# A change to a kernel

A Trainium2 kernel in raw Bass. Each change is traced through the code before it is run; then its result is given, and at the end why.

## The inputs

From the reference program:

~~~python
D_MODEL = 1024
BATCH = 1
SEQ = 1024
DEPTH = 1
RWKV_HEADS = 8
RWKV_HEAD_DIM = 64
RWKV_DIM = RWKV_HEADS * RWKV_HEAD_DIM
DECAY_LORA = 64
ICLR_LORA = 64
GATE_LORA = 128
RWKV_GN_EPS = 64e-5
FOX_HEADS = 8
FOX_HEAD_DIM = 64
FOX_DIM = FOX_HEADS * FOX_HEAD_DIM
Q_BLOCK = 128
SSM_HEADS = 16
SSM_HEAD_DIM = 64
SSM_DIM = SSM_HEADS * SSM_HEAD_DIM
SSM_GROUPS = 2
SSM_STATE = 128
CONV_WIDTH = 4
SSD_CHUNK = 128
SSM_CONV_DIM = SSM_DIM + 2 * SSM_GROUPS * SSM_STATE
NORM_EPS = 1e-5
N_BRANCHES = 3
RWKV_COLS = 3 * RWKV_DIM + DECAY_LORA + ICLR_LORA + GATE_LORA
FOX_COLS = 3 * FOX_DIM + FOX_HEADS
SSM_COLS = SSM_DIM + SSM_CONV_DIM + SSM_HEADS
GATE_COLS = N_BRANCHES * D_MODEL
OFF_FOX = RWKV_COLS
OFF_SSM = OFF_FOX + FOX_COLS
OFF_GATE = OFF_SSM + SSM_COLS
IN_COLS = OFF_GATE + GATE_COLS
N_EXPERTS = 32
N_EXPERT_GROUPS = 4
EXPERTS_PER_GROUP = N_EXPERTS // N_EXPERT_GROUPS
TOP_K = 2
D_EXPERT = 512
DISPATCH_BLOCK = 128
DEEPNORM_ALPHA = (2 * DEPTH) ** 0.25
~~~

The reference program's inputs, by name, type and shape:

~~~text
x: float32 [1, 1024, 1024]
w_in: float32 [1, 1024, 8984]
rwkv_mu: float32 [1, 1792]
rwkv_w0: float32 [1, 512]
rwkv_w_up: float32 [1, 64, 512]
rwkv_a0: float32 [1, 512]
rwkv_a_up: float32 [1, 64, 512]
rwkv_g_up: float32 [1, 128, 512]
rwkv_k_k: float32 [1, 512]
rwkv_k_a: float32 [1, 512]
rwkv_r_k: float32 [1, 512]
rwkv_gn_g: float32 [1, 512]
rwkv_gn_b: float32 [1, 512]
fox_f_bias: float32 [1, 8]
ssm_conv_w: float32 [1, 4, 1536]
ssm_conv_b: float32 [1, 1536]
ssm_dt_bias: float32 [1, 16]
ssm_a_log: float32 [1, 16]
ssm_d: float32 [1, 16]
ssm_norm_g: float32 [1, 1024]
gate_bias: float32 [1, 3, 1024]
w_br_rwkv: float32 [1, 512, 1024]
w_br_fox: float32 [1, 512, 1024]
w_br_ssm: float32 [1, 1024, 1024]
w_out: float32 [1, 1024, 1024]
ln1_g: float32 [1, 1024]
ln1_b: float32 [1, 1024]
router_w: float32 [1024, 32]
router_bias: float32 [32]
exp_w_gate: float32 [1, 32, 1024, 512]
exp_w_up: float32 [1, 32, 1024, 512]
exp_w_down: float32 [1, 32, 512, 1024]
ln2_g: float32 [1, 1024]
ln2_b: float32 [1, 1024]
~~~

## The kernel

This version passes the check below. Parts that the changes do not touch are left out, as marked.

~~~python
from contextlib import ExitStack
import numpy as np
import concourse.bass as bass
from concourse import mybir
F32 = mybir.dt.float32
F32R = mybir.dt.float32r
BF16 = mybir.dt.bfloat16
I32 = mybir.dt.int32
U32 = mybir.dt.uint32
ALU = mybir.AluOpType
ACT = mybir.ActivationFunctionType
AX = mybir.AxisListType
P = 128
D = 1024
T = 1024
KD = D // P
NT = T // P
HALF = 512
RH, HD = 8, 64
RT = RH * HD // P
FH = 8
SH, SG, SN = 16, 2, 128
ST = SH * HD // P
NCONV = 12
TAPS = 4
E, EG, EPG = 32, 4, 8
DE = 512
FF = DE // P
OVER = 15
N_BLOCKS = E + OVER
N_LISTED = N_BLOCKS + N_BLOCKS % 2
# ... lines 32 to 37 left out
T_Z, T_XBC = 22, 30
T_GATE = 42
N_TILES = 66
GATES_IN_SI = [3 * KD - 2, 3 * KD - 1]
GATES_IN_RI, GATES_IN_RC, GATE_IN_FA, GATE_IN_RO = [KD + 5, KD + 6], [KD + 7], KD + 4, KD + 3
GATES_AHEAD = [GATE_IN_RO, GATE_IN_FA] + GATES_IN_RI + GATES_IN_RC
# ... lines 44 to 50 stand in the diff
MATS = {}
_at = 0
for _name, _n in (("ident", P), ("ones", P), ("before", P), ("before_or_at", P), ("head_ones", P), ("experts", E),
                  ("group_of", E), ("slot0", N_LISTED), ("row0", 16), ("over_ids", 16),
                  ("reset", T)):
    MATS[_name] = _at
# ... lines 57 to 59 left out
def constant_matrices():
    m = np.zeros((P, N_MATS), np.float32)
    i, j = np.arange(P)[:, None], np.arange(P)[None, :]
    def put(name, what):
        m[:, MATS[name]:MATS[name] + what.shape[1]] = what
    put("ident", (i == j) * 1.0)
    put("ones", np.ones((P, P)))
# ... lines 67 to 77 left out
class Chain:
    def __init__(self, eng, sem, per_round=0):
        self.eng, self.sem, self.n, self.base, self.per_round = eng, sem, 0, 0, per_round
    def round(self, i):
        assert self.n in (0, self.per_round) or self.base is None, (self.n, self.per_round)
        self.base, self.n = i * self.per_round, 0
    def __call__(self, ins):
        self.n += 1
        ins.then_inc(self.sem, 1)
        self.eng.wait_ge(self.sem, self.base + self.n)
    def done(self):
        assert self.n == self.per_round, (self.n, self.per_round)
class Space:
# ... lines 91 to 102 left out
    def sb(self, name, shape, dt=F32):
        return self.ctx.enter_context(self.nc.sbuf_tensor(f"{self.stage}_sb_{name}", shape, dt))
    def ps(self, name, shape, dt=F32):
        return self.ctx.enter_context(self.nc.psum_tensor(f"{self.stage}_ps_{name}", shape, dt))
    def sem(self, name):
        self.sems.append(self.nc.alloc_semaphore(f"{self.stage}_{name}"))
        return self.sems[-1]
    def block(self):
        return self.nc.Block(no_gpsimd_drain=True)
def wait_apart(eng, sem, value, stood):
    eng.wait_ge(sem, value)
    eng.sem_inc(stood, 1)
def col(k, name, i=0):
    return k.cols[:, bass.ds(i + COLS[name], 1)]
def mat(k, name, n=P, at=0):
    m, at = (k.rwkv_mats, at - RWKV_MATS) if MATS[name] >= RWKV_MATS else (k.mats, at)
    return m[:, MATS[name] + at:MATS[name] + at + n]
# ... lines 120 to 126 left out
def project_parts(nc, out, w, x, halves=(0, 1)):
# ... lines 128 to 133 left out
def split(eng, high, low, full, rounded, count, done, stood):
    eng.sem_inc(stood, 1)
    eng.tensor_copy(high, full).then_inc(rounded, 1)
    wait_apart(eng, rounded, count, stood)
    eng.tensor_tensor(low, full, high, ALU.subtract).then_inc(done, 1)
class SplitWeights:
    def __init__(self, s, used, k):
        self.full = s.sb("w", [P, KD, P])
        self.high, self.low = [k.next_high, s.sb("w_high", [P, KD, P], F32R)], [k.next_low, s.sb("w_low", [P, KD, P], F32R)]
        self.loaded, self.rounded, self.ready, self.stood = (s.sem(n) for n in (
# ... lines 144 to 161 left out
class HalvedWeights:
    HK = KD // 2
    def __init__(self, s, used, k):
        self.full = s.sb("w", [P, self.HK, P])
        self.high, self.low = [k.next_high, s.sb("w_high", [P, KD, P], F32R)], [k.next_low, s.sb("w_low", [P, KD, P], F32R)]
        self.loaded, self.rounded, self.ready, self.stood = (s.sem(n) for n in (
# ... lines 168 to 189 left out
class UnitWeights:
    HK = KD // 2
    def __init__(self, s, used, k):
        self.full = s.sb("w", [P, self.HK, P])
        self.high, self.low = ([t[:, b * self.HK:(b + 1) * self.HK, :] for b in range(2)] for t in (k.next_high, k.next_low))
        self.loaded, self.rounded, self.ready, self.stood = (s.sem(n) for n in (
# ... lines 196 to 209 left out
BLK = 32
PER_HEAD = P // BLK
def rwkv_inputs(nc, k):
    with Space(nc, "ri") as s:
# ... lines 214 to 226 left out
        ps_x, ps_t = s.ps("x", [P, 2, HALF]), s.ps("t", [P, 2, HALF])
        (up_loaded, ch_out, tok_out, v_out, pairs_out, lb_in, inv_out) = (s.sem(n) for n in (
            "up_loaded", "ch_out", "tok_out", "v_out", "pairs_out", "lb_in", "inv_out"))
        (projected, lora_w, lora_a, norm_sum, bonus_sum, pairs_done, turned, v_turned) = (s.sem(n) for n in (
            "projected", "lora_w", "lora_a", "norm_sum", "bonus_sum", "pairs_done", "turned", "v_turned"))
# ... lines 232 to 261 left out
        with s.block() as block:
# ... lines 263 to 410 left out
                        last = nc.tensor.transpose(by_chunk(out)[:, c, :], src(c), mat(k, "ident"))
# ... lines 412 to 641 left out
            def _(dve):
# ... lines 643 to 712 left out
                for j in range(BLK - 1):
                    below, cols = BLK - 1 - j, j + 1
                    shape = [P, 2, below, cols]
# ... lines 716 to 726 left out
def rwkv_chunks(nc, k):
    with Space(nc, "rc") as s:
# ... lines 729 to 735 left out
        x, xt = ([k.room[:, 5 + 2 * n + b, :].rearrange("p (h t) -> p h t", h=RH) for b in range(2)] for n in range(2))
# ... lines 737 to 742 left out
        ps_l = [s.ps(f"l{n}", [P, HALF]) for n in range(2)]
# ... lines 744 to 752 left out
        zeroed, stood, s_summed = [s.sem(f"zeroed{b}") for b in range(2)], s.sem("stood"), s.sem("s_summed")
# ... lines 754 to 772 left out
        with s.block() as block:
# ... lines 774 to 805 left out
            def _(pe):
                mm = nc.tensor.matmul
# ... lines 808 to 871 left out
                def through(back, n):
                    c, b, first = back
                    if n == 0:
# ... lines 875 to 877 left out
                        for h in range(RH):
                            cols = slice(h * HD, h * HD + HD)
# ... lines 880 to 976 left out
            def _(act):
                copy = nc.scalar.copy
# ... lines 979 to 1008 left out
                def keep_gate(c):
# ... lines 1010 to 1013 left out
                    nc.scalar.activation(gate, ps_g[:, :, :].rearrange("p a b -> p (a b)"), ACT.Sigmoid,
                                         bias=col(k, "gate_bias", g)).then_inc(gate_kept, 1)
# ... lines 1016 to 1035 left out
def rwkv_merge(nc, k):
    with Space(nc, "ro") as s:
        g_up = [s.sb(f"g_up{b}", [P, P]) for b in range(2)]
        yc, sq, sd = ([s.sb(f"{n}{b}", [P, T]) for b in range(2)] for n in ("yc", "sq", "sd"))
        yn = s.sb("yn", [P, T])
        eps = s.sb("eps", [P, 1])
        high_o, low_o = (s.sb(f"{n}_o", [P, RT, T], F32R) for n in ("high", "low"))
        w_b = s.sb("w_b", [P, RT, P])
        high_b, low_b = ([s.sb(f"{m}_b{b}", [P, RT, P], F32R) for b in range(2)] for m in ("high", "low"))
# ... lines 1045 to 1063 left out
        with s.block() as block:
# ... lines 1065 to 1190 left out
            def _(dve):
                nc.vector.memset(eps[:, :], RWKV_EPS).then_inc(eps_set, 1)
                link = Chain(dve, last)
                def center(i):
                    dve.wait_ge(summed, i + 1)
                    if i >= 2:
                        dve.wait_ge(sq_ready, i - 1)
                    nc.vector.scalar_tensor_tensor(yc[i % 2][:, :], flat(ps_m[0]), -1.0 / HD, k.rwkv_oT[:, i, :],
                                                   ALU.mult, ALU.add).then_inc(centered, 1)
# ... lines 1200 to 1232 left out
DT_AT, SMALL, LOW_AT = 32, 48, 64
def fox_project(nc, k):
    with Space(nc, "fp") as s:
# ... lines 1236 to 1240 left out
        qk_high, qk_low = ([s.sb(f"qk_{n}{b}", [P, T], F32R) for b in range(2)] for n in ("high", "low"))
        c_high, c_low = (s.sb(f"c_{n}", [FH, T], F32R) for n in ("high", "low"))
        raw, ab, ln, sums = (k.room[0:SMALL, 6 + n, :] for n in range(4))
        fs, ds = slice(0, FH), slice(DT_AT, SMALL)
        carry, dt = k.room[0:SMALL, 4, :], ab[ds, :]
        bias, a_exp = s.sb("bias", [SMALL, 1]), s.sb("a_exp", [SMALL, 1])
        last_row = k.room[:, 5, KD * SMALL:KD * SMALL + P]
        qk_d = k.fox_qk.rearrange("n (t two) d s -> n t (two d) s", two=2)
        ps = [s.ps(f"t{b}", [P, 2, HALF]) for b in range(2)]
# ... lines 1250 to 1255 left out
        rounded, v_ready, small_ready, cums_stored, stood = (s.sem(n) for n in (
# ... lines 1257 to 1267 left out
        with s.block() as block:
# ... lines 1269 to 1344 left out
            def _(act):
                def keep_high(n):
                    act.wait_ge(projected, n + 3)
                    act.wait_ge(stored[n % 2], 32 * (n // 2) + 32)
                    nc.scalar.activation(qk_high[n % 2][:, :], ps[n % 2][:, :, :].rearrange("p a b -> p (a b)"), ACT.Copy,
                                         scale=HD ** -0.5 if n < pairs else 1.0).then_inc(copied, 1)
# ... lines 1351 to 1391 left out
                v.tensor_copy(last_row[:, :], mat(k, "ident")[:, P - 1:P].to_broadcast([P, P])).then_inc(row_ready, 1)
# ... lines 1393 to 1433 left out
def fox_attend(nc, k):
    with Space(nc, "fa") as s:
        PAIRS, LONG, QW = NT // 2, NT // 2, 32
# ... lines 1437 to 1445 left out
        ps_t, ps_u = s.ps("t", [P, NT, P]), s.ps("u", [P, LONG, P])
# ... lines 1447 to 1472 left out
        with s.block() as block:
# ... lines 1474 to 1492 left out
            def _(pe):
# ... lines 1494 to 1496 left out
                mm = nc.tensor.matmul
# ... lines 1498 to 1520 left out
                        t = nc.tensor.transpose(ps_u[:, j, :], p_short[:, j * P:(j + 1) * P], mat(k, "ident"))
# ... lines 1522 to 1527 left out
                        t = nc.tensor.transpose(ps_t[:, j, :], p_long[:, j * P:(j + 1) * P], mat(k, "ident"))
# ... lines 1529 to 1532 left out
                        t = nc.tensor.transpose(ps_t[:, j, :], p_long[:, j * P:(j + 1) * P], mat(k, "ident"))
# ... lines 1534 to 1571 left out
                        m = nc.tensor.transpose(ps_t[:, (i % 2) * 4 + t, :], o[:, i, t * P:(t + 1) * P], mat(k, "ident"))
                    m.then_inc(o_turned, 1)
            @block.scalar
            def _(act):
# ... lines 1576 to 1579 left out
                nc.scalar.activation(gate, ps_t[:, :, :].rearrange("p c t -> p (c t)"), ACT.Sigmoid,
                                     bias=col(k, "gate_bias", GATE_IN_FA)).then_inc(gate_kept, 1)
# ... lines 1582 to 1636 left out
                v.tensor_copy(eye[:, :], mat(k, "ident")).then_inc(consts, 1)
                v.tensor_scalar(far[:, :], mat(k, "before"), NEG, None, ALU.mult).then_inc(consts, 1)
# ... lines 1639 to 1679 left out
def ssm_inputs(nc, k):
    with Space(nc, "si") as s:
        spare = k.mixer_oT.rearrange("p a t -> p (a t)")
        raw = spare[:, 2 * T:3 * T + 8]
        acc = [spare[:, b * T:(b + 1) * T] for b in range(2)]
        out = [s.sb(f"out{b}", [P, T]) for b in range(2)]
        ps = [s.ps(f"t{b}", [P, 2, HALF]) for b in range(2)]
        ps_t = s.ps("turn", [P, NT, P])
        projected, copied, convolved, silu_done, kept, turned, turn_copied = (s.sem(n) for n in (
# ... lines 1689 to 1700 left out
        with s.block() as block:
# ... lines 1702 to 1719 left out
                        m = nc.tensor.transpose(ps_t[:, c, :], out[b][:, c * P:(c + 1) * P], mat(k, "ident"))
# ... lines 1721 to 1738 left out
            def _(act):
# ... lines 1740 to 1762 left out
                nc.scalar.activation(out[0][:, :], ps[0][:, :, :].rearrange("p a b -> p (a b)"), ACT.Sigmoid,
                                     bias=col(k, "gate_bias", GATES_IN_SI[0])).then_inc(gate_kept, 1)
# ... lines 1765 to 1787 left out
            def _(dve):
# ... lines 1789 to 1804 left out
                    link(nc.vector.tensor_scalar(a, raw[:, 8:8 + T], tap(t, 3), col(k, "conv_b", t), ALU.mult, ALU.add))
# ... lines 1806 to 1809 left out
                def scale(t):
# ... lines 1811 to 1827 left out
def ssm_mix(nc, k):
    PAIRS, PER = SH // 2, ST // SG
    with Space(nc, "sm") as s:
# ... lines 1831 to 1835 left out
        eps, started = s.sb("eps", [P, 1]), s.sb("started", [P, NT, SH])
# ... lines 1837 to 1855 left out
        with s.block() as block:
# ... lines 1857 to 1887 left out
            def _(pe):
                mm = nc.tensor.matmul
# ... lines 1890 to 1935 left out
                def sums(g):
# ... lines 1937 to 1961 left out
            def _(act):
# ... lines 1963 to 1990 left out
                def root(g):
# ... lines 1992 to 2037 left out
            def _(dve):
# ... lines 2039 to 2082 left out
                    v.scalar_tensor_tensor(y(i), y(i), col(k, "ssm_d", i), flat(ps_y), ALU.mult, ALU.add).then_inc(y_taken, 1)
# ... lines 2084 to 2090 left out
                def norm(g, lo, hi):
                    dve.wait_ge(inv_done, g + 1)
                    dve.wait_ge(squared, PER * (g + 1))
                    for j in range(lo, hi):
                        t = PER * g + j
                        v.scalar_tensor_tensor(y(t), y(t), col(k, "norm_g", t), acc[:, :], ALU.mult, ALU.mult).then_inc(normed, 1)
# ... lines 2097 to 2122 left out
def merge_branch(nc, k, n, made):
    n_c, at, o = RT, n * RT, k.mixer_oT
    with Space(nc, f"mg{n}") as s:
        w_b = s.sb("w_b", [P, RT, P])
        high_b, low_b = ([s.sb(f"{m}_b{b}", [P, RT, P], F32R) for b in range(2)] for m in ("high", "low"))
# ... lines 2128 to 2250 left out
def merge_ssm(nc, k):
    gates = [k.mixer_oT[:, c, :] for c in range(RT)] + [k.ssm[:, ST + c, :] for c in range(NCONV - ST)]
    with Space(nc, "mg2") as s:
        term = [k.ssm_zs, k.ssm_acc]
        banks = [s.ps(f"g{b}", [P, 2, HALF]) for b in range(4)]
        ps = banks[2:] + banks[:2]
        (used, gate_kept, o_rounded, o_ready, termed, summed, before_in) = (s.sem(m) for m in (
            "used", "gate_kept", "o_rounded", "o_ready", "termed", "summed", "before_in"))
        y_gated, y_squared, squares_summed, root_done, inv_done, normed, eps_set = (s.sem(m) for m in (
            "y_gated", "y_squared", "squares_summed", "root_done", "inv_done", "normed", "eps_set"))
        PER = ST // SG
        last, eps = k.ssm[:, ST - 1, :], s.sb("eps", [P, 1])
# ... lines 2263 to 2272 left out
        with s.block() as block:
            @block.sync
            def _(sp):
# ... lines 2276 to 2278 left out
                for i in range(KD):
# ... lines 2280 to 2290 left out
                    sp.dma_start(w.full[:, :, :], k.w_br[i, :, 2 * RT:2 * RT + ST, :]).then_inc(w.loaded, 16)
# ... lines 2292 to 2299 left out
            def _(pe):
                pe.sem_inc(used, 2)
                for t in range(n_own):
                    if t >= 4:
                        pe.wait_ge(gate_kept, t - 3)
                    if t == 3:
                        pe.wait_ge(root_done, 1)
# ... lines 2307 to 2319 left out
                            nc.tensor.matmul(ps[3][:, half, :], mat(k, "ones"), k.ssm_acc[:, at], start=True, stop=False)
                            m = nc.tensor.matmul(ps[3][:, half, :], mat(k, "ones"), k.ssm_zs[:, at], start=False, stop=True)
                        m.then_inc(squares_summed, 1)
                for i in range(KD):
# ... lines 2324 to 2329 left out
                    for half in range(2):
                        q = slice(half * HALF, (half + 1) * HALF)
                        for c in range(ST):
                            if i == 0:
                                pe.wait_ge(o_ready, half * ST + c + 1)
# ... lines 2335 to 2340 left out
            def _(act):
# ... lines 2342 to 2349 left out
                nc.scalar.activation(k.ssm_acc[:, :], flat(ps[3]), ACT.Ln, bias=eps[:, :], scale=1.0 / (PER * P)
                                     ).then_inc(root_done, 1)
                act.wait_ge(root_done, 1)
                nc.scalar.activation(k.ssm_acc[:, :], k.ssm_acc[:, :], ACT.Exp, scale=-0.5).then_inc(inv_done, 1)
                for i in range(n_own):
# ... lines 2355 to 2357 left out
                    if i == n_own - 2:
                        act.wait_ge(half_left, 1)
                        act.wait_ge(normed, PER)
                        for half in range(2):
                            if half == 1:
                                act.wait_ge(used, n_own + 2)
                            for c in range(ST):
                                nc.scalar.copy(k.x_high[:, c, tokens[half]], k.ssm[:, c, tokens[half]]).then_inc(o_rounded, 1)
                act.wait_ge(k.w_out_in[0], 16)
                act.wait_ge(o_ready, 2 * ST)
                nc.scalar.copy(k.first_w_high, k.w_out_raw[0]).then_inc(first_w_rounded, 1)
                act.wait_ge(k.w_out_in[1], 16)
                nc.scalar.copy(k.second_w_high, k.w_out_raw[1]).then_inc(second_w_rounded, 1)
                act.wait_ge(second_w_rounded, 1)
            @block.vector
            def _(dve):
                nc.vector.memset(eps[:, :], NORM_EPS).then_inc(eps_set, 1)
                nc.vector.scalar_tensor_tensor(last, last, col(k, "ssm_d", ST - 1), flat(k.last_y), ALU.mult, ALU.add).then_inc(taken, 1)
# ... lines 2376 to 2382 left out
                for t in range(PER, ST):
                    nc.vector.scalar_tensor_tensor(k.ssm[:, t, :], k.ssm[:, t, :], col(k, "norm_g", t), k.ssm_acc[:, :],
                                                   ALU.mult, ALU.mult).then_inc(normed, 1)
                dve.wait_ge(normed, PER)
                for half in range(2):
                    for c in range(ST):
                        dve.wait_ge(o_rounded, half * ST + c + 1)
                        nc.vector.tensor_tensor(k.x_low[:, c, tokens[half]], k.ssm[:, c, tokens[half]],
                                                k.x_high[:, c, tokens[half]], ALU.subtract).then_inc(o_ready, 1)
                dve.wait_ge(before_in, 16)
                for i in range(KD - 1):
# ... lines 2394 to 2404 left out
                    if i == 2:
                        dve.wait_ge(first_w_rounded, 1)
                        nc.vector.tensor_tensor(k.first_w_low, k.w_out_raw[0], k.first_w_high, ALU.subtract).then_inc(first_w_ready, 1)
# ... lines 2408 to 2410 left out
                for half, ready in ((0, (half_done, 1)), (1, (used, n_own + KD + 2))):
# ... lines 2412 to 2417 left out
                    if half == 0:
                        dve.wait_ge(summed, KD - 1)
                        dve.wait_ge(last_summed, 1)
                        dve.wait_ge(first_rounded, 1)
                        nc.vector.tensor_tensor(k.first_low, k.merged[:, :, 0:P], k.first_high, ALU.subtract).then_inc(first_ready, 1)
                dve.wait_ge(last_summed, 2)
                dve.wait_ge(first_ready, 1)
def layer_norm(nc, dve, link, r, out, ln, mv, stats, sd, halves, stood, aggregated, wait_root):
    v = nc.vector
# ... lines 2427 to 2438 stand in the diff
    idx_of, cand, sel, oh1, oh2 = (t[:, lo:hi, :] for t in (*grids, k.sel, *k.chosen))
    best, first, second, g_one, g_best = (t[:, 0:n_t * EG] for t in rows)
    def first_of_max(values, index, n, width, one_hot, value):
        shape = [P, n, width]
        link(v.tensor_reduce(value, values, AX.X, ALU.max))
        link(tt(one_hot, values, value.unsqueeze(2).to_broadcast(shape), ALU.is_lt))
        link(v.scalar_tensor_tensor(one_hot, one_hot, float(P), index, ALU.mult, ALU.add))
        link(v.tensor_reduce(first[:, 0:n], one_hot, AX.X, ALU.min))
        link(tt(one_hot, index, first[:, 0:n].unsqueeze(2).to_broadcast(shape), ALU.is_equal))
# ... lines 2448 to 2451 left out
    link(tt(sel, k.aff[:, lo:hi, :], bias[:, :].unsqueeze(1).to_broadcast([P, n_t, E]), ALU.add))
    first_of_max(by_group(sel), by_group(idx_of), n_t * EG, EPG, by_group(oh1), best)
    link(v.scalar_tensor_tensor(cand, oh1, NEG, sel, ALU.mult, ALU.add))
    first_of_max(by_group(cand), by_group(idx_of), n_t * EG, EPG, by_group(oh2), second)
    link(tt(second, second, best, ALU.add))
    first_of_max(by_tile(second), idx_of[:, :, 0:EG], n_t, EG, by_tile(g_one), g_best[:, 0:n_t])
    of_group = g_one.unsqueeze(2).to_broadcast([P, n_t * EG, EPG])
    link(tt(by_group(oh1), by_group(oh1), of_group, ALU.mult))
    link(tt(by_group(oh2), by_group(oh2), of_group, ALU.mult))
def out_project(nc, k):
    with Space(nc, "op") as s:
        w_raw = k.w_out_raw
        w_high = [k.first_w_high, k.second_w_high] + [s.sb(f"w_high{n}", [P, 2, D], F32R)[:, :, :] for n in (2, 3)]
        w_low = [k.first_w_low] + [s.sb(f"w_low{n}", [P, 2, D], F32R)[:, :, :] for n in (1, 2, 3)]
        high, low = ([first, s.sb(f"{n}1", [P, KD, P], F32R)] for n, first in (("high", k.first_high), ("low", k.first_low)))
        r = [s.sb(f"r{b}", [P, D]) for b in range(2)]
        x1 = [s.sb(f"x1{b}", [P, D]) for b in range(2)]
# ... lines 2469 to 2479 stand in the diff
        x_in = [s.sem(f"x_in{b}") for b in range(2)]
        stored = [s.sem(f"stored{b}") for b in range(2)]
        w_in = k.w_out_in
        w_rounded, w_ready, high_ready, low_ready = (s.sem(n) for n in ("w_rounded", "w_ready", "high_ready", "low_ready"))
        (ln_in, router_in, projected, mixed, aggregated, root_done, x1_ready, turned, turn_copied,
         logits_done, logits_copied, aff_ready, eps_set, last, halves, stood) = (s.sem(n) for n in (
             "ln_in", "router_in", "projected", "mixed", "aggregated", "root_done", "x1_ready", "turned",
             "turn_copied", "logits_done", "logits_copied", "aff_ready", "eps_set", "last",
# ... lines 2488 to 2493 stand in the diff
                    body(2 * i + b, b)
        with s.block() as block:
            @block.sync
            def _(sp):
                for b in range(2):
                    sp.sem_inc(stored[b], 16)
                for n in range(2):
                    sp.dma_start(ln[:, n, :], k.ln1[n:n + 1, :].partition_broadcast(P)).then_inc(ln_in, 16)
                sp.dma_start(w_r[:, :, :], k.router_w).then_inc(router_in, 16)
                sp.dma_start(b_r[:, :], k.router_b.partition_broadcast(P)).then_inc(router_in, 16)
                def load(t, b):
                    sp.dma_start(r[b][:, :], x_rows[bass.ds(t, 1)].rearrange("a p d -> (a p) d")).then_inc(x_in[b], 16)
                def store(t, b):
                    sp.wait_ge(x1_ready, t + 3)
                    sp.dma_start(x1_rows[bass.ds(t, 1)].rearrange("a p d -> (a p) d"), x1[b][:, :]).then_inc(stored[b], 16)
                load(0, 0)
                load(1, 1)
# ... lines 2511 to 2516 stand in the diff
                for b in range(2):
                    sp.wait_ge(stored[b], 16 + 8 * NT)
            @block.gpsimd
            def _(pool):
                def round_off(t, b):
                    pool.wait_ge(projected, t + 1)
                    nc.gpsimd.tensor_copy(high[b][:, :, :], k.merged[:, :, bass.ts(t, P)]).then_inc(high_ready, 1)
                pool.sem_inc(high_ready, 1)
                round_off(1, 1)
                with pool.Fori(1, NT // 2) as i:
# ... lines 2527 to 2529 left out
            def _(pe):
                mm = nc.tensor.matmul
                pe.sem_inc(projected, 2)
                def part(b, h, d):
                    at = slice(h * HALF, (h + 1) * HALF)
                    return times(nc, ps[b][:, h, :], (high[b][:, d, :], low[b][:, d, :]),
                                 (w_high[d // 2][:, d % 2, at], w_low[d // 2][:, d % 2, at]), d == 0, d == KD - 1)
# ... lines 2537 to 2544 left out
                def mix(t, b, halves=(0, 1)):
                    if halves[0] == 0:
                        pe.wait_ge(low_ready, t + 1)
                        pe.wait_ge(mixed, t + 1)
                    for h in halves:
                        for d in range(KD):
                            m = part(b, h, d)
# ... lines 2552 to 2572 stand in the diff
                        turn(2 * i + b - 1, 1 - b)
                        logits(2 * i + b - 2, b)
                mix(NT - 2, 0)
                turn(NT - 3, 1)
                logits(NT - 4, 0)
                logits(NT - 3, 1)
                mix(NT - 1, 1, (0,))
# ... lines 2580 to 2588 stand in the diff
            def _(act):
                act.sem_inc(turn_copied, 2)
                act.sem_inc(logits_copied, 2)
                act.sem_inc(logits_done, 2)
                act.wait_ge(eps_set, 1)
                for n in range(2, KD // 2):
                    act.wait_ge(w_in[n], 16)
# ... lines 2596 to 2616 stand in the diff
                        out_of_psum(2 * i + b - 1, 1 - b)
                        keep_logits(2 * i + b - 2, b)
                out_of_psum(NT - 3, 1)
# ... lines 2620 to 2636 stand in the diff
            def _(dve):
                v = nc.vector
                v.memset(eps[:, :], LN_EPS).then_inc(eps_set, 1)
                dve.sem_inc(mixed, 2)
                dve.sem_inc(x1_ready, 2)
                dve.sem_inc(turned, 2)
                def rest(t, b):
                    dve.wait_ge(high_ready, t + 1)
                    dve.wait_ge(projected, t + 1)
                    v.tensor_tensor(low[b][:, :, :], k.merged[:, :, bass.ts(t, P)], high[b][:, :, :], ALU.subtract
                                    ).then_inc(low_ready, 1)
                dve.sem_inc(low_ready, 1)
                for n in range(1, KD // 2):
                    if n == KD // 2 - 1:
                        rest(1, 1)
# ... lines 2652 to 2657 stand in the diff
                    link.base = t * 3
                    dve.wait_ge(x_in[b], (t - b) * 8 + 16)
                    dve.wait_ge(projected, t + 3)
                    v.scalar_tensor_tensor(r[b][:, :], r[b][:, :], ALPHA, ps[b][:, :, :].rearrange("p a b -> p (a b)"),
                                           ALU.mult, ALU.add).then_inc(mixed, 1)
# ... lines 2663 to 2682 stand in the diff
def route(nc, k):
    with Space(nc, "rt") as s:
        def grid(name):
            return s.sb(name, [P, NT, E])
        eq, pos = (grid(n) for n in ("eq", "pos"))
        oh1, oh2 = k.chosen
        filled = s.sb("filled", [P, E, NT - 1])
        both, upto, before, again = (s.sb(n, [P, E * NT]) for n in ("both", "upto", "before", "again"))
# ... lines 2691 to 2701 left out
        ps_idle, IDLE_PRODUCTS = s.ps("idle", [P, HALF]), 6
# ... lines 2703 to 2705 left out
        with s.block() as block:
            @block.vector
            def _(dve):
                v, link = nc.vector, Chain(dve, last)
# ... lines 2710 to 2715 left out
                tt(before[:, :], upto[:, :], both[:, :], ALU.subtract).then_inc(picked, 1)
# ... lines 2717 to 2719 left out
                link(v.tensor_tensor_scan(iota[:, :], mat(k, "ones"), mat(k, "ones"), -1.0, ALU.mult, ALU.add))
                dve.wait_ge(counted, 1)
                more = [P, E, NT - 1]
                link(tt(filled[:, :, :], ps_count[:, 0:E].unsqueeze(2).to_broadcast(more),
                        mat(k, "slot0", NT - 1, 1).unsqueeze(1).to_broadcast(more), ALU.is_gt))
                link(v.tensor_reduce(over[:, :], filled[:, :, :], AX.X, ALU.add))
                link(v.tensor_tensor_scan(over_end[:, :], one_e[:, :], over[:, :], 0.0, ALU.mult, ALU.add))
                link(tt(over_slot[:, :], over_end[:, :], over[:, :], ALU.subtract))
                link(ts(over_slot[:, :], over_slot[:, :], float(P), float((E - 1) * P), ALU.mult, ALU.add))
                link(tt(over_slot[:, :], over_slot[:, :], mat(k, "slot0", E), ALU.subtract))
                dve.wait_ge(ranked, 1)
                link(ts(pos[:, :, :], ps_rank[:, :, :], float(P), None, ALU.is_ge))
                link(tt(pos[:, :, :], pos[:, :, :], over_slot[:, :].unsqueeze(1).to_broadcast([P, NT, E]), ALU.mult))
# ... lines 2733 to 2741 left out
                shape = [P, NT, N_LISTED]
                for j in range(2):
# ... lines 2744 to 2746 left out
                    tt(at_place[:, j], iota[:, :].unsqueeze(1).to_broadcast([P, NT, P]),
                       place[:, :, j:j + 1].to_broadcast([P, NT, P]), ALU.is_equal).then_inc(listed, 1)
# ... lines 2749 to 2756 left out
            def _(pe):
                mm = nc.tensor.matmul
                pe.wait_ge(picked, 2)
                mm(ps_count[:, 0:E], mat(k, "ones"), by_tile[1][:, NT - 1, :], start=True, stop=True).then_inc(counted, 1)
                mm(ps_rank[:, :, :], mat(k, "before"), by_tile[0], start=True, stop=False)
                pe.wait_ge(picked, 3)
                mm(ps_rank[:, :, :], mat(k, "ones"), by_tile[2], start=False, stop=True).then_inc(ranked, 1)
# ... lines 2764 to 2783 left out
            def _(act):
# ... lines 2785 to 2787 left out
                for part in range(2):
                    for h in range(2):
                        act.wait_ge(k.landing[part][h], 16)
                        nc.scalar.copy(part_half(k.high[part], h), part_half(k.landed[part], h)).then_inc(high_done, 1)
# ... lines 2792 to 2804 left out
def experts(nc, k):
    with Space(nc, "ex") as s:
        high, low = k.high, [s.sb(f"low{n}", [P, KD * DE], F32R) for n in range(3)]
        xb = k.xb
        gate, h = s.sb("gate", [P, DE]), s.sb("h", [P, DE])
        xt = [[s.sb(f"xt{b}{i}", [P, KD, P], F32R) for i in range(2)] for b in range(2)]
# ... lines 2811 to 2817 left out
        of_choice, both = [s.sb(f"of_choice{n}", [P, NT]) for n in range(2)], s.sb("both", [P, NT])
        affinity, summed, shared, over_last = (s.sem(n) for n in ("affinity", "summed", "shared", "over_last"))
# ... lines 2820 to 2892 left out
                        m = nc.tensor.transpose(ps_x[:, c, :], xb[b][:, c::KD], mat(k, "ident"))
# ... lines 2894 to 2910 left out
                        m = nc.tensor.transpose(ps_h[:, c, :], h[:, c::FF], mat(k, "ident"))
# ... lines 2912 to 3085 left out
def overflow_experts(nc, k):
    with Space(nc, "ov") as s:
        w_g, w_u, w_d = s.sb("w_g", [P, KD, DE]), s.sb("w_u", [P, KD, DE]), s.sb("w_d", [P, FF, D])
        xb, idx, row, w_idx = k.xb[0], s.sb("idx", [P, 1], U32), s.sb("row", [P, 1], U32), s.sb("w_idx", [P, 1], U32)
        xt, gate, h, ht = s.sb("xt", [P, KD, P]), s.sb("gate", [P, DE]), s.sb("h", [P, DE]), s.sb("ht", [P, FF, P])
# ... lines 3091 to 3109 left out
        with s.block() as block:
# ... lines 3111 to 3128 left out
            def _(pe):
                mm = nc.tensor.matmul
# ... lines 3131 to 3133 left out
                        m = nc.tensor.transpose(ps_x[:, c, :], xb[:, c::KD], mat(k, "ident"))
# ... lines 3135 to 3142 left out
                        m = nc.tensor.transpose(ps_h[:, c, :], h[:, c::FF], mat(k, "ident"))
# ... lines 3144 to 3170 left out
def combine(nc, k):
    with Space(nc, "cb") as s:
        x1 = [k.landed[n][:, :].rearrange("p (t d) -> p t d", d=D) for n in X1_LANDED]
        ln = k.landed[LAST_DOWN][:, :].rearrange("p (t d) -> p t d", d=D)
# ... lines 3175 to 3177 left out
        total, less, spread, sd = ([s.sb(f"{n}{b}", [P, 1]) for b in range(2)] for n in ("total", "less", "spread", "sd"))
        eps = s.sb("eps", [P, 1])
        ps = [s.ps(f"t{b}", [P, 2, HALF]) for b in range(2)]
        stored = [s.sem(f"stored{b}") for b in range(2)]
        y_in = [s.sem(f"y_in{t}") for t in range(NT)]
        (weights_ready, weighted, summed, mean_ready, squared, root_done, inv_ready, scaled, normed, eps_set) = (s.sem(n) for n in (
            "weights_ready", "weighted", "summed", "mean_ready", "squared", "root_done", "inv_ready", "scaled", "normed", "eps_set"))
        out_rows = k.out.rearrange("a (n p) d -> (a n) p d", p=P)
        IDLE_PRODUCTS = 16
        with s.block() as block:
# ... lines 3188 to 3212 left out
            def _(act):
# ... lines 3214 to 3222 left out
                for t in range(NT):
# ... lines 3224 to 3232 left out
                    nc.scalar.activation(sd[b][:, :], spread[b][:, :], ACT.Sqrt, bias=eps[:, :], scale=1.0 / D
                                         ).then_inc(root_done, 1)
# ... lines 3235 to 3237 left out
            def _(dve):
                v = nc.vector
                v.memset(eps[:, :], LN_EPS).then_inc(eps_set, 1)
# ... lines 3241 to 3250 left out
                def norm(t):
                    b = t % 2
                    dve.wait_ge(squared, t + 1)
                    v.scalar_tensor_tensor(r[b][:, :], r[b][:, :], less[b][:, :], ln[:, 0, :], ALU.add, ALU.mult
                                           ).then_inc(scaled, 1)
                    dve.wait_ge(root_done, t + 1)
                    v.reciprocal(sd[b][:, :], sd[b][:, :]).then_inc(inv_ready, 1)
                    dve.wait_ge(inv_ready, t + 1)
                    dve.wait_ge(scaled, t + 1)
                    if t >= 2:
                        dve.wait_ge(stored[b], 16 * (t // 2))
                    v.scalar_tensor_tensor(res[b][:, :], r[b][:, :], sd[b][:, :], ln[:, 1, :], ALU.mult, ALU.add
                                           ).then_inc(normed, 1)
# ... lines 3264 to 3281 left out
def trunk(nc, aps, stages=None):
    k = Trunk(aps)
    Space.held = []
    with ExitStack() as ctx:
        def sb(name, shape, dt=F32):
            return ctx.enter_context(nc.sbuf_tensor(name, shape, dt))
        k.mats = sb("mats", [P, RWKV_MATS])
        k.cols = sb("cols", [P, N_COLS])
        k.aff, k.sel = sb("aff", [P, NT, E]), sb("sel", [P, NT, E])
# ... lines 3291 to 3296 left out
        room = early.enter_context(nc.sbuf_tensor("room", [P, NCONV - SG, T], F32))
# ... lines 3298 to 3313 left out
        with ExitStack() as mixers:
            def mixer_sb(name, shape, dt=F32):
                return mixers.enter_context(nc.sbuf_tensor(name, shape, dt))
            k.mixer_oT = k.rwkv_oT = k.fox_oT = early.enter_context(
                nc.sbuf_tensor("mixer_oT", [P, RT, T], F32, side="right"))[:, :, :]
# ... lines 3319 to 3336 left out
            k.ssm = ssm_life.enter_context(nc.sbuf_tensor("ssm", [P, NCONV, T], F32, side="right"))
# ... lines 3338 to 3344 left out
            def over_ssm(name, shape, dt=F32):
                return early.enter_context(nc.sbuf_tensor(name, shape, dt, side="right"))[:, :, :]
            over_ssm("ssm_gates", [P, NCONV - ST, T])
# ... lines 3348 to 3354 left out
        with ExitStack() as landing:
            k.xb = [landing.enter_context(nc.sbuf_tensor(f"xb{n}", [P, D], F32)) for n in range(2)]
            k.landed = [landing.enter_context(nc.sbuf_tensor(f"landed{n}", [P, KD * DE], F32)) for n in range(3)]
            k.high = [landing.enter_context(nc.sbuf_tensor(f"high{n}", [P, KD * DE], F32R)) for n in range(3)]
            k.landing = [[landing.enter_context(nc.semaphore(f"landing{n}{h}")) for h in range(2)] for n in range(3)]
# ... lines 3360 to 3363 left out
def lay_out(inputs):
# ... lines 3365 to 3368 left out
    main = np.concatenate([w_in[:, :fox], w_in[:, fox:fox + 1024], w_in[:, ssm:ssm + 1024 + 1536], w_in[:, gate:]], axis=1)
    def tiles(w):
        kk, n = w.shape
        return np.ascontiguousarray(w.reshape(kk // P, P, n // P, P).transpose(2, 1, 0, 3))
    def rows(w):
        return np.ascontiguousarray(w.reshape(w.shape[0] // P, P, w.shape[1]).transpose(1, 0, 2))
    def per_channel(v):
        return v.reshape(-1, P).T
    cols = np.concatenate([
        per_channel(a["rwkv_mu"][0]), per_channel(a["rwkv_w0"][0]), per_channel(a["rwkv_a0"][0]),
# ... lines 3379 to 3385 stand in the diff
        "mats_d": constant_matrices(),
        "cols_d": np.ascontiguousarray(cols),
        "w_tiles": tiles(main),
        "w_fox_v": rows(w_in[:, fox + 1024:fox + 1536]),
        "w_small": rows(np.concatenate([w_in[:, fox + 1536:fox + 1544], np.zeros((D, 24), np.float32),
                                        w_in[:, gate - SH:gate]], axis=1)),
# ... lines 3392 to 3395 left out
        "w_br": np.concatenate([tiles(a["w_br_rwkv"][0]), tiles(a["w_br_fox"][0]), tiles(a["w_br_ssm"][0])], axis=2),
        "w_out": rows(a["w_out"][0]),
        "ln1": np.concatenate([a["ln1_g"], a["ln1_b"]]), "ln2": np.concatenate([a["ln2_g"], a["ln2_b"]]),
# ... lines 3399 to 3402 left out
def kernel(**inputs):
# ... lines 3404 to 3407 left out
    aps = {n: nc.dram_tensor(n, v.shape, mybir.dt.from_np(v.dtype), kind="ExternalInput").ap() for n, v in arrays.items()}
# ... lines 3409 to 3412 left out
~~~

## The check

Each version is built for the chip and then run in the instruction-level simulator with its race detector on. The run must end, and the outputs must be finite and agree with the reference within bounds. A version can fail by a data race, a semaphore race, a deadlock, NaN or inf, wrong values, a read of memory that it has not written, or a refusal by the build. The simulator fills memory that was never written with NaN and refuses most reads of bytes that still belong to an earlier tile. The race detector takes semaphore waits and drains, with what follows from them, as order. Queue order serves between TensorE's matmuls and transposes, except in the row-tile case below; on another engine it does not order a compute instruction's write after an earlier compute instruction's read, whatever the distance. It also counts as data races, when nothing orders them, two engines on one PSUM bank and 32-partition quadrant, reads included; two matmuls from different row tiles of one tiling mode into one bank and quadrant; and two Pool instructions in which different Q7 cores both read or both write the same 16 partitions, the cores being counted from each operand's start partition. A wait on an engine's compute instruction covers its earlier compute instructions. Most reads of SBUF or PSUM bytes last written under another tensor's name are refused, padding included.

## Change 1, to the kernel above

~~~diff
--- before.py
+++ after.py
@@ -44,7 +44,8 @@
 COLS = {}
 _at = 0
 for _name, _n in (("mu", 14), ("w0", RT), ("a0", RT), ("k_k", RT), ("k_a", RT), ("r_k", RT), ("gn_g", RT), ("gn_b", RT),
-                  ("conv_w", TAPS * NCONV), ("conv_b", NCONV), ("ssm_d", ST), ("norm_g", ST), ("gate_bias", 3 * KD)):
+                  ("conv_w", TAPS * NCONV), ("conv_b", NCONV), ("ssm_d", ST), ("norm_g", ST), ("gate_bias", 3 * KD),
+                  ("ln1_g", KD), ("ln1_b", KD)):
     COLS[_name] = _at
     _at += _n
 N_COLS = _at
@@ -2427,12 +2428,12 @@
     link(v.bn_stats(stats[:, 0, :], r[:, 0:HALF]))
     v.bn_stats(stats[:, 1, :], r[:, HALF:D]).then_inc(halves, 1)
     wait_apart(dve, halves, aggregated[2], stood)
-    v.bn_aggr(mv[:, :], stats[:, :, :]).then_inc(*aggregated[:2])
+    v.bn_aggr(mv, stats[:, :, :]).then_inc(*aggregated[:2])
     dve.wait_ge(aggregated[0], aggregated[2])
-    link(v.scalar_tensor_tensor(r[:, :], r[:, :], mv[:, 0:1], ln[:, 0, :], ALU.subtract, ALU.mult))
+    link(v.scalar_tensor_tensor(out, r[:, :], mv[:, 0:1], ln[:, 0, :], ALU.subtract, ALU.mult))
     wait_root()
-    link(v.reciprocal(sd[:, :], sd[:, :]))
-    return v.scalar_tensor_tensor(out, r[:, :], sd[:, :], ln[:, 1, :], ALU.mult, ALU.add)
+    link(v.reciprocal(sd, sd))
+    return v.scalar_tensor_tensor(out, out, sd, ln[:, 1, :], ALU.mult, ALU.add)
 def choose_experts(nc, k, link, bias, grids, rows, lo, hi):
     v, n_t = nc.vector, hi - lo
     tt = v.tensor_tensor
@@ -2469,11 +2470,15 @@
         ln = s.sb("ln", [P, 2, D])
         w_r, b_r = s.sb("w_r", [P, KD, E]), s.sb("b_r", [P, E])
         xt = [s.sb(f"xt{b}", [P, KD, P]) for b in range(2)]
-        stats, mv, sd, eps = s.sb("stats", [P, 2, 6]), s.sb("mv", [P, 2]), s.sb("sd", [P, 1]), s.sb("eps", [P, 1])
+        stats, mv, sd, eps = s.sb("stats", [P, 2, 6]), s.sb("mv", [P, NT, 2]), s.sb("sd", [P, NT]), s.sb("eps", [P, 1])
+        w_g, w_b, w_sums, raw = (s.sb("w_g", [P, KD, E]), s.sb("w_b", [P, KD, E]), s.sb("w_sums", [P, 2, E]),
+                                 s.sb("raw", [P, NT, E]))
+        w_scaled, sums_done, sums_kept, centering, centered = (s.sem(n) for n in (
+            "w_scaled", "sums_done", "sums_kept", "centering", "centered"))
         warm, table_in = s.sb("warm", [P, 1]), s.sem("table_in")
         grids = [s.sb(n, [P, NT, E]) for n in ("idx_of", "cand")]
         rows = [s.sb(n, [P, NT * EG]) for n in ("best", "first", "second", "g_one", "g_best")]
-        picks, IDLE_PRODUCTS = s.sem("picks"), 18
+        picks = s.sem("picks")
         ps = [s.ps(f"t{b}", [P, 2, HALF]) for b in range(2)]
         ps_t = s.ps("turn", [P, KD, P])
         ps_l = [s.ps(f"l{b}", [P, HALF]) for b in range(2)]
@@ -2488,6 +2493,8 @@
              "halves", "stood"))
         x_rows = k.x.rearrange("a (n p) d -> (a n) p d", p=P)
         x1_rows = k.x1_d.rearrange("(n p) d -> n p d", p=P)
+        def of_tile(grid, t):
+            return grid[:, bass.ds(t, 1), :].rearrange("p a e -> p (a e)")
         def tiles(eng, body):
             with eng.Fori(0, NT // 2) as i:
                 for b in range(2):
@@ -2511,6 +2518,7 @@
                 with sp.Fori(0, NT // 2 - 1) as i:
                     for b in range(2):
                         store(2 * i + b, b)
+                        sp.wait_ge(turned, 2 * i + b + 3)
                         load(2 * i + b + 2, b)
                 for b in range(2):
                     store(NT - 2 + b, b)
@@ -2552,21 +2560,27 @@
                     if halves[-1] == 1:
                         m.then_inc(projected, 1)
                 def turn(t, b):
-                    pe.wait_ge(x1_ready, t + 3)
+                    pe.wait_ge(mixed, t + 3)
                     pe.wait_ge(turn_copied, t + 2)
                     for c in range(KD):
-                        m = nc.tensor.transpose(ps_t[:, c, :], x1[b][:, c * P:(c + 1) * P], mat(k, "ident"))
+                        m = nc.tensor.transpose(ps_t[:, c, :], r[b][:, c * P:(c + 1) * P], mat(k, "ident"))
                     m.then_inc(turned, 1)
                 def logits(t, b):
                     pe.wait_ge(turn_copied, t + 3)
                     pe.wait_ge(logits_copied, t + 1)
+                    pe.wait_ge(sums_kept, 1)
                     for c in range(KD):
-                        m = mm(ps_l[b][:, 0:E], xt[b][:, c, :], w_r[:, c, :], start=(c == 0), stop=(c == KD - 1))
+                        m = mm(ps_l[b][:, 0:E], xt[b][:, c, :], w_g[:, c, :], start=(c == 0), stop=(c == KD - 1))
                     m.then_inc(logits_done, 1)
                 first_mix()
                 mix(1, 1)
                 turn(0, 0)
-                pe.wait_ge(router_in, 32)
+                pe.wait_ge(w_scaled, 2)
+                for n, scaled in enumerate((w_g, w_b)):
+                    for c in range(KD):
+                        m = mm(ps_l[0][:, (n + 1) * E:(n + 2) * E], mat(k, "ones"), scaled[:, c, :], start=(c == 0),
+                               stop=(c == KD - 1))
+                m.then_inc(sums_done, 1)
                 with pe.Fori(1, NT // 2 - 1) as i:
                     for b in range(2):
                         mix(2 * i + b, b)
@@ -2580,9 +2594,6 @@
                 turn(NT - 2, 0)
                 mix(NT - 1, 1, (1,))
                 logits(NT - 2, 0)
-                pe.wait_ge(mixed, NT + 1)
-                for n in range(IDLE_PRODUCTS):
-                    mm(ps[0][:, n % 2, :], high[1][:, n % KD, :], w_high[n % 4][:, 0, 0:HALF], start=True, stop=True)
                 turn(NT - 1, 1)
                 logits(NT - 1, 1)
             @block.scalar
@@ -2596,21 +2607,23 @@
                     nc.scalar.copy(w_high[n], w_raw[n]).then_inc(w_rounded, 1)
                 def root(t):
                     act.wait_ge(aggregated, t + 1)
-                    nc.scalar.activation(sd[:, :], mv[:, 1:2], ACT.Sqrt, bias=eps[:, :]).then_inc(root_done, 1)
+                    nc.scalar.activation(sd[:, bass.ds(t, 1)], of_tile(mv, t)[:, 1:2], ACT.Sqrt, bias=eps[:, :]
+                                         ).then_inc(root_done, 1)
                 def out_of_psum(t, b):
                     act.wait_ge(turned, t + 3)
                     act.wait_ge(logits_done, t + 1)
                     nc.scalar.copy(xt[b][:, :, :], ps_t[:, :, :]).then_inc(turn_copied, 1)
                 def keep_logits(t, b):
                     act.wait_ge(logits_done, t + 3)
-                    nc.scalar.copy(k.aff[:, bass.ds(t, 1), :].rearrange("p a e -> p (a e)"), ps_l[b][:, 0:E]
-                                   ).then_inc(logits_copied, 1)
+                    nc.scalar.copy(of_tile(raw, t), ps_l[b][:, 0:E]).then_inc(logits_copied, 1)
                 root(0)
                 root(1)
                 out_of_psum(0, 0)
-                def affinity(t, b):
-                    act.wait_ge(logits_done, t + 3)
-                    nc.scalar.activation(k.aff[:, t, :], ps_l[b][:, 0:E], ACT.Sigmoid).then_inc(aff_ready, 1)
+                act.wait_ge(sums_done, 1)
+                nc.scalar.copy(w_sums[:, :, :].rearrange("p n e -> p (n e)"), ps_l[0][:, E:3 * E]).then_inc(sums_kept, 1)
+                def affinity(t):
+                    act.wait_ge(centered, t - (NT - 2) + 2)
+                    nc.scalar.activation(k.aff[:, t, :], k.aff[:, t, :], ACT.Sigmoid, scale=-1.0).then_inc(aff_ready, 1)
                 with act.Fori(1, NT // 2 - 1) as i:
                     for b in range(2):
                         root(2 * i + b)
@@ -2620,17 +2633,17 @@
                 root(NT - 2)
                 keep_logits(NT - 4, 0)
                 keep_logits(NT - 3, 1)
-                act.wait_ge(logits_copied, NT)
-                nc.scalar.activation(k.aff[:, 0:NT - 2, :], k.aff[:, 0:NT - 2, :], ACT.Sigmoid).then_inc(aff_ready, 1)
+                act.wait_ge(centered, 1)
+                nc.scalar.activation(k.aff[:, 0:NT - 2, :], k.aff[:, 0:NT - 2, :], ACT.Sigmoid, scale=-1.0).then_inc(aff_ready, 1)
                 nc.scalar.activation(warm[:, :], eps[:, :], ACT.Sqrt).then_inc(table_in, 1)
                 out_of_psum(NT - 2, 0)
+                out_of_psum(NT - 1, 1)
                 root(NT - 1)
                 act.wait_ge(root_done, NT)
                 act.wait_ge(table_in, 1)
                 nc.scalar.activation(warm[:, :], eps[:, :], ACT.Sigmoid).then_inc(table_in, 1)
-                affinity(NT - 2, 0)
-                out_of_psum(NT - 1, 1)
-                affinity(NT - 1, 1)
+                affinity(NT - 2)
+                affinity(NT - 1)
                 act.wait_ge(aff_ready, 3)
                 act.wait_ge(table_in, 2)
             @block.vector
@@ -2652,6 +2665,10 @@
                     if n >= 2:
                         dve.wait_ge(w_rounded, n - 1)
                     v.tensor_tensor(w_low[n], w_raw[n], w_high[n], ALU.subtract).then_inc(w_ready, 1)
+                dve.wait_ge(router_in, 32)
+                for n, (scaled, name) in enumerate(((w_g, "ln1_g"), (w_b, "ln1_b"))):
+                    v.tensor_tensor(scaled[:, :, :], w_r[:, :, :], k.cols[:, COLS[name]:COLS[name] + KD].unsqueeze(2).to_broadcast(
+                        [P, KD, E]), ALU.mult).then_inc(w_scaled, 1)
                 dve.wait_ge(ln_in, 32)
                 def norm(t, b):
                     link = Chain(dve, last)
@@ -2663,20 +2680,37 @@
                     dve.wait_ge(mixed, t + 3)
                     dve.wait_ge(stored[b], (t - b) * 8 + 16)
                     dve.wait_ge(turned, t + 1)
-                    layer_norm(nc, dve, link, r[b], x1[b][:, :], ln, mv, stats, sd, halves, stood, (aggregated, 1, t + 1),
+                    layer_norm(nc, dve, link, r[b], x1[b][:, :], ln, of_tile(mv, t), stats, sd[:, bass.ds(t, 1)], halves, stood, (aggregated, 1, t + 1),
                                lambda: dve.wait_ge(root_done, t + 1)).then_inc(x1_ready, 1)
-                with dve.Fori(0, NT // 2 - 1) as i:
-                    for b in range(2):
-                        norm(2 * i + b, b)
-                        rest(2 * i + b + 2, b)
+                for t in range(NT - 2):
+                    norm(t, t % 2)
+                    rest(t + 2, t % 2)
                 picking = Chain(dve, picks)
                 experts = mat(k, "experts", E).unsqueeze(1).to_broadcast([P, NT, E])
                 picking(v.tensor_copy(grids[0][:, :, :], experts))
                 norm(NT - 2, 0)
-                dve.wait_ge(router_in, 32)
+                center = Chain(dve, centering)
+                n_t = NT - 2
+                shape = [P, n_t, E]
+                aff, mean, root = k.aff[:, 0:n_t, :], mv[:, 0:n_t, 0:1].to_broadcast(shape), sd[:, 0:n_t].unsqueeze(2).to_broadcast(shape)
+                sums = [w_sums[:, n, :].unsqueeze(1).to_broadcast(shape) for n in range(2)]
+                dve.wait_ge(sums_kept, 1)
+                center(v.tensor_tensor(aff, sums[0], mean, ALU.mult))
+                dve.wait_ge(logits_copied, NT)
+                center(v.tensor_tensor(aff, aff, raw[:, 0:n_t, :], ALU.subtract))
+                center(v.tensor_tensor(aff, aff, root, ALU.mult))
+                v.tensor_tensor(aff, aff, sums[1], ALU.subtract).then_inc(centered, 1)
+                def center_last(t, b):
+                    dve.wait_ge(logits_done, t + 3)
+                    center(v.scalar_tensor_tensor(k.aff[:, t, :], w_sums[:, 0, :], mv[:, t, 0:1], ps_l[b][:, 0:E],
+                                                  ALU.mult, ALU.subtract))
+                    v.scalar_tensor_tensor(k.aff[:, t, :], k.aff[:, t, :], sd[:, t:t + 1], w_sums[:, 1, :],
+                                           ALU.mult, ALU.subtract).then_inc(centered, 1)
                 dve.wait_ge(aff_ready, 1)
                 choose_experts(nc, k, picking, b_r, grids, rows, 0, NT - 2)
                 norm(NT - 1, 1)
+                center_last(NT - 2, 0)
+                center_last(NT - 1, 1)
                 dve.wait_ge(aff_ready, 3)
                 choose_experts(nc, k, picking, b_r, grids, rows, NT - 2, NT)
 UNUSED = 2 * T
@@ -3379,7 +3413,7 @@
         per_channel(a["rwkv_k_k"][0]), per_channel(a["rwkv_k_a"][0]), per_channel(a["rwkv_r_k"][0]),
         per_channel(a["rwkv_gn_g"][0]), per_channel(a["rwkv_gn_b"][0]), per_channel(a["ssm_conv_w"][0]),
         per_channel(a["ssm_conv_b"][0]), per_channel(np.repeat(a["ssm_d"][0], HD)), per_channel(a["ssm_norm_g"][0]),
-        per_channel(a["gate_bias"][0])], axis=1)
+        per_channel(a["gate_bias"][0]), per_channel(a["ln1_g"][0]), per_channel(a["ln1_b"][0])], axis=1)
     return {
         "x": a["x"],
         "x_t": np.ascontiguousarray(a["x"][0].T.reshape(KD, P, T)),
~~~

### Trace

1. Hunks in order.
 - COLS gains `ln1_g`, `ln1_b` (KD = 8 columns each), so `k.cols` grows 64 B.
 - `layer_norm` takes `mv`, `sd` as APs; the centered product goes to `out`, not `r`.
 - `mv` becomes [P, NT, 2], `sd` [P, NT]; new `w_g`, `w_b`, `w_sums`, `raw`, five semaphores; `IDLE_PRODUCTS` goes.
 - `of_tile` helper. SP waits `turned` before a load.
 - PE turns `r[b]`, multiplies by `w_g`, and sums `w_g`, `w_b` into `ps_l[0]` columns E:3E. The idle products and their `mixed` wait go.
 - ACT: per-tile `sd`, logits to `raw`, `w_sums` copy, sigmoids with scale -1, `out_of_psum(NT - 1, 1)` before `root(NT - 1)`.
 - DVE: scaled weights, unrolled loop, centering of `k.aff`.
 - Host: two arrays appended to `cols`.

2. Is the arithmetic the same function? The logit is sum((r-m)/s*g*w) + sum(b*w) = (raw - m*G)/s + B. The bulk code makes `sums[0]*mean`, minus `raw`, times `root`, minus `sums[1]`: that is -(logit). `scale=-1.0` restores the sign. `center_last` does (G*m - psum), then (aff*sd - B): the same value. `sd` holds the reciprocal because `link(v.reciprocal(sd, sd))` ran for that tile.

3. Do the channel layouts agree? `per_channel` puts v[c*P+p] at [p, c]. The transposes take `r[b][:, c * P:(c + 1) * P]`, so channel c*P+p meets `w_g[p, c]`, the same indexing that `w_r` served with `x1`. The host order (after `gate_bias`) matches COLS. `ln1_g` has a leading depth axis, as the concatenate into "ln1" shows, so `[0]` gives a vector of 1024. `k.cols` lives in the outer context. The lines that load it are left out.

4. Sums in PSUM. An all-ones stationary operand gives each output partition the sum over partitions, accumulated over eight c. Does the second group's start destroy the first group's result? The Trainium skill's PSUM page says a first matmul clears only written bits over the bank, not data, and the `w_g` group is complete by then. Columns 32:64 survive. ACT reads E:3E after `sums_done` 1, and each `logits` waits `sums_kept` 1, so PE does not touch bank `ps_l[0]` during that read. `w_g` and `w_b` are fully written at `w_scaled` 2, after `router_in` 32.

5. Who may overwrite `r[b]`? `turned` starts at 2, and turn(t) makes it t+3. SP for i=0, b=0 waits `x1_ready` 3 and `turned` 3 before load(2): turn(0) is finished, and so are norm(0)'s reads. For t=5 it waits 8 before load(7). Turn(t) itself waits `mixed` t+3, the residual write of the same tile (count starts at 2). The start increment of `turned` precedes any norm on DVE, so 3 cannot be met without turn(0).

6. `x1[b]` is now written earlier, by the centered product. norm(t) waits `stored[b]` at (t-b)*8+16 before `layer_norm`: for t=2, 24. One start of 16 plus only part of a store could reach 24?
 Correction: (t-b)*8+16 with t=2, b=0 is 32, the full start plus one complete store. t=7, b=1 gives 64 = 16 + 3*16, complete. The in-place final op follows the linked centered write and the linked reciprocal. Three links per norm agree with `link.base = t * 3`.

7. Start order. PE: first_mix, mix(1), turn(0), sums, then mix(2), turn(1), logits(0). ACT: root(0), root(1), out_of_psum(0), then `sums_done`. root(1) needs norm(1), which needs `projected` 4 from mix(1), issued before PE waits on anything from ACT's later part. turn(0) needs `mixed` 3. DVE posts `w_scaled` before its first norm. No cycle. Middle trip T=4: PE mix(4) needs `mixed` 5 (norm(2)); turn(3) needs `turn_copied` 5 (out_of_psum(2)), which ACT runs after root(3); norm(3) needs load(3), which needs turn(1). All are earlier events.

8. Tail. PE: mix(6), turn(5), logits(4), logits(5), mix(7) first half, turn(6), mix(7) second half, logits(6), turn(7), logits(7). ACT: root(6), keep 4 and 5, `centered` 1, sigmoid, warm, out_of_psum(6), out_of_psum(7), root(7), affinities. DVE: norm(6), bulk centering, `aff_ready` 1, choose, norm(7), the two `center_last`.
 Does ACT's `centered` 1 depend on anything behind it? norm(6) needs root(6), already issued; `logits_copied` 8 = 2 + 6 keeps, already issued. Then out_of_psum(6) needs `turned` 9 and `logits_done` 7; turn(6) needs `mixed` 9 and `turn_copied` 8. Satisfied.

9. Does the move of out_of_psum(7) ahead of root(7) lock? It needs `turned` 10; turn(7) needs `mixed` 10, and DVE posts that inside norm(7) before waiting for `root_done` 8. `projected` 10 comes from mix(7), ahead of turn(7) in PE's queue. turn(7) needs `turn_copied` 9 from out_of_psum(6). `logits_done` 8 is logits(5). Then root(7) follows, so norm(7) ends, `center_last(6)` needs `logits_done` 9 and gives `centered` 2, tile 7 gives 3, and ACT waits exactly 2 and 3. The chain ends.

10. Buffer reuse at the tail: xt[1] is overwritten by out_of_psum(7) after logits(5); `ps_l[0]` by logits(6) after keep(4) (`logits_copied` 7), `ps_l[1]` by logits(7) after keep(5). DVE reads `ps_l[0]` while PE may write `ps_l[1]`: `s.ps(f"l{b}", [P, HALF])` is 2 KiB each, so separate banks. The removed `mixed` NT+1 wait guarded only the idle writes into `ps[0]`; turn(6) holds the same value.

11. DVE's own hazards: each step on `k.aff` before the last passes through `center(...)`, waiting on `centering`. The last step posts `centered`, and ACT's in-place sigmoid waits for it. `mv` and `sd` have a column per tile, so root(t+1) no longer shares bytes with the final op of tile t. `center_last` writes rows 6 and 7 only, while choose(0:6) reads others. `stats` is reused only after the `aggregated` wait. `raw[0:6]` is fully written at `logits_copied` 8, and `w_sums` at `sums_kept` 1.

12. Legality: `center_last` has one PSUM tensor input; its pointer scalars are [P, 1] SBUF columns. Broadcast inputs are plain zero-step reads. `of_tile` merges a size-1 axis, as the former `k.aff` expression did, also with the register index.

13. Space: the stage adds about 3 KiB for `w_g`, `w_b`, `raw`, plus 256 B and about 84 B, and 64 B for `cols`. The total cannot be formed, since allocations are left out. The five extra semaphores are in the same position.

14. Weighing: no fault was met. The riskiest new access is PE's transpose of `r[b]` against the reload, closed by `sp.wait_ge(turned, 2 * i + b + 3)`; next is the tail reorder, closed by `mixed` being posted before the root wait. What remains is unseen space, and rounding in the centering after the product, which in fp32 should be small. The forecast is a pass.

Verdict before the run: it passes the check (chance of passing: 85 in 100).

### Result

The version passed the check. It also gave the right result on a Trainium2 chip.

## Why change 1 passed

A near version failed with a data race:

~~~text
PsumBankConflict: PSUM bank conflict (core 0): PE WRITE(op_ps_l0) and the earlier Activation READ(op_ps_l0) both use PSUM bank 6, partitions 0-31, and nothing orders them: the earlier instruction is Activation instruction #640 and engine PE is only synchronized with Activation instructions through #639.
Prior Instruction I-13911 : ACT TensorCopy wait:S[op_sums_done]>=1 out=[dt.float32@op_sb_w_sums_set:[[64, 128], [1, 64]]] in=[dt.float32@op_ps_l0_set+32:[[512, 128], [1, 64]]]  update:S[op_sums_kept]++1
[cut]
~~~

From that version to this one:

~~~diff
--- before.py
+++ after.py
@@ -2569,4 +2569,5 @@
                     pe.wait_ge(turn_copied, t + 3)
                     pe.wait_ge(logits_copied, t + 1)
+                    pe.wait_ge(sums_kept, 1)
                     for c in range(KD):
                         m = mm(ps_l[b][:, 0:E], xt[b][:, c, :], w_g[:, c, :], start=(c == 0), stop=(c == KD - 1))
@@ -2682,8 +2683,7 @@
                     layer_norm(nc, dve, link, r[b], x1[b][:, :], ln, of_tile(mv, t), stats, sd[:, bass.ds(t, 1)], halves, stood, (aggregated, 1, t + 1),
                                lambda: dve.wait_ge(root_done, t + 1)).then_inc(x1_ready, 1)
-                with dve.Fori(0, NT // 2 - 1) as i:
-                    for b in range(2):
-                        norm(2 * i + b, b)
-                        rest(2 * i + b + 2, b)
+                for t in range(NT - 2):
+                    norm(t, t % 2)
+                    rest(t + 2, t % 2)
                 picking = Chain(dve, picks)
                 experts = mat(k, "experts", E).unsqueeze(1).to_broadcast([P, NT, E])
~~~

The tightest place is bank 6, `ps_l[0]`. PE puts the two column sums in columns 32:96, ACT copies them to `w_sums`, and `logits(0, 0)` then writes columns 0:32 of the same bank.

The line that holds is `pe.wait_ge(sums_kept, 1)`. The other waits of `logits` do not reach the copy. For t = 0, `logits_copied` 1 is already met by `act.sem_inc(logits_copied, 2)`. `turn_copied` 3 comes from `out_of_psum(0, 0)`, which ACT issues before the `w_sums` copy.

The near version lacked that wait. Its message names PE's write to `op_ps_l0` and ACT's read of `op_ps_l0_set+32`, in bank 6, partitions 0-31. PE was synchronized only through #639, and the copy is #640. #639 is likely the `out_of_psum(0, 0)` copy, and the PE write is likely `logits(0, 0)`, since the message prints neither instruction.

The deciding rule is in the message and in the Trainium skill's PSUM page: two engines on one bank and quadrant need an order even at disjoint columns. By that page, such an overlap is an error on the chip too. The near version was not run there.

The message does not involve the second difference, the DVE loop written out in Python.

The trace in hindsight. Step 4 decided it: it closed the bank with "each `logits` waits `sums_kept` 1", the wait whose absence broke the near version.

Step 6 first wrote 24 for t = 2 and corrected it itself: (2 - 0) * 8 + 16 = 32. The tail counts hold: `logits_copied` 8 = 2 + 6, `turned` 10 and `turn_copied` 9 for tile 7, and `centered` 2 and 3.

Step 14 ranked the `r[b]` reload as the riskiest access and left the sums bank out of its summary.

Steps 3 and 13 rested on left-out lines, the load of `k.cols` and the space and semaphore totals. The pass settles those and the rounding doubt.

To carry over. When new results are parked in unused columns of a PSUM bank that a later matmul writes, check that the writer's waits cover the reader: the reader's own semaphore serves, and so does that of a later compute instruction of its engine. A wait on the reading engine's preceding instruction, or one already met by a start increment, does not cover that read.
